# Query sum-of-squares moved to split F32R matmuls, plus a reworked schedule for loading x and for the first FFN tiles

A Trainium2 kernel in raw Bass, reviewed for correctness before it was run.

## The reference

~~~python
import jax, jax.numpy as jnp
from jax import lax
import numpy as np
D_MODEL = 1024
BATCH = 1
SEQ = 1024
DEPTH = 1
CONV_WIDTH = D_MODEL
CONV_K = 3
N_Q_HEADS = 16
N_KV_HEADS = 2
HEAD_DIM = 64
ATTN_WIDTH = N_Q_HEADS * HEAD_DIM
KV_WIDTH = N_KV_HEADS * HEAD_DIM
GROUP = N_Q_HEADS // N_KV_HEADS
WINDOW = 128
BLOCK = 128
PROJ_WIDTH = 3 * CONV_WIDTH + ATTN_WIDTH + 2 * KV_WIDTH
D_FF = 2816
FFN_RESIDUAL = 0.5
N_BRANCHES = 2
EPS = 1e-6
NEG_INF = -1e30
kernel_name = "hybrid_shortconv_swa_sink_macaron_block"
def rms_norm(x, w):
    xf = x.astype(jnp.float32)
    y = xf * lax.rsqrt(jnp.mean(xf * xf, axis=-1, keepdims=True) + EPS)
    return (y * w.astype(jnp.float32)).astype(x.dtype)
def swiglu(x, w_gate, w_up, w_down):
    return (jax.nn.silu(x @ w_gate) * (x @ w_up)) @ w_down
def causal_depthwise_conv(z, w):
    S = z.shape[1]
    zp = jnp.pad(z, ((0, 0), (CONV_K - 1, 0), (0, 0)))
    y = zp[:, 0:S] * w[0]
    for k in range(1, CONV_K):
        y = y + zp[:, k:k + S] * w[k]
    return y
def sliding_window_attention(q, k, v, sinks):
    B, S = q.shape[0], q.shape[1]
    nb = S // BLOCK
    qb = q.reshape(B, nb, BLOCK, N_KV_HEADS, GROUP, HEAD_DIM)
    pad = jnp.zeros((B, BLOCK, N_KV_HEADS, HEAD_DIM), k.dtype)
    kp = jnp.concatenate([pad, k], axis=1).reshape(B, nb + 1, BLOCK, N_KV_HEADS, HEAD_DIM)
    vp = jnp.concatenate([pad, v], axis=1).reshape(B, nb + 1, BLOCK, N_KV_HEADS, HEAD_DIM)
    kb = jnp.concatenate([kp[:, :-1], kp[:, 1:]], axis=2)
    vb = jnp.concatenate([vp[:, :-1], vp[:, 1:]], axis=2)
    scale = HEAD_DIM ** -0.5
    scores = jnp.einsum('bnqhgd,bnkhd->bnhgqk', qb, kb).astype(jnp.float32) * scale
    qpos = jnp.arange(BLOCK)[:, None] + BLOCK
    kpos = jnp.arange(2 * BLOCK)[None, :]
    band = (kpos <= qpos) & (qpos - kpos < WINDOW)
    not_pad = (jnp.arange(nb)[:, None, None] > 0) | (kpos[None] >= BLOCK)
    mask = band[None] & not_pad
    scores = jnp.where(mask[None, :, None, None], scores, NEG_INF)
    sink = sinks.astype(jnp.float32).reshape(N_KV_HEADS, GROUP)[None, None, :, :, None, None]
    sink = jnp.broadcast_to(sink, scores.shape[:-1] + (1,))
    probs = jax.nn.softmax(jnp.concatenate([scores, sink], axis=-1), axis=-1)[..., :-1]
    out = jnp.einsum('bnhgqk,bnkhd->bnqhgd', probs.astype(v.dtype), vb)
    return out.reshape(B, S, ATTN_WIDTH)
def setup_inputs(seed: int = 0) -> dict:
    key = jax.random.key(seed)
    ks = jax.random.split(key, 24)
    L, D = DEPTH, D_MODEL
    def w(k, shape, fan_in):
        return jax.random.normal(k, shape, jnp.float32) * fan_in ** -0.5
    def gain(k, shape):
        return 1.0 + 0.05 * jax.random.normal(k, shape, jnp.float32)
    return {
        "x": jax.random.normal(ks[0], (BATCH, SEQ, D), jnp.float32),
        "ffn1_norm": gain(ks[1], (L, D)),
        "ffn1_w_gate": w(ks[2], (L, D, D_FF), D),
        "ffn1_w_up": w(ks[3], (L, D, D_FF), D),
        "ffn1_w_down": w(ks[4], (L, D_FF, D), D_FF),
        "mix_norm": gain(ks[5], (L, D)),
        "w_in": w(ks[6], (L, D, PROJ_WIDTH), D),
        "conv_w": w(ks[7], (L, CONV_K, CONV_WIDTH), CONV_K),
        "q_norm": gain(ks[8], (L, HEAD_DIM)),
        "k_norm": gain(ks[9], (L, HEAD_DIM)),
        "sinks": 0.5 * jax.random.normal(ks[10], (L, N_Q_HEADS), jnp.float32),
        "w_conv_out": w(ks[11], (L, CONV_WIDTH, D), CONV_WIDTH),
        "w_attn_out": w(ks[12], (L, ATTN_WIDTH, D), ATTN_WIDTH),
        "w_branch_gate": w(ks[13], (L, D, N_BRANCHES * D), D),
        "b_branch_gate": 0.02 * jax.random.normal(ks[14], (L, N_BRANCHES * D), jnp.float32),
        "w_out": w(ks[15], (L, D, D), D),
        "ffn2_norm": gain(ks[16], (L, D)),
        "ffn2_w_gate": w(ks[17], (L, D, D_FF), D),
        "ffn2_w_up": w(ks[18], (L, D, D_FF), D),
        "ffn2_w_down": w(ks[19], (L, D_FF, D), D_FF),
    }
def reference(x, ffn1_norm, ffn1_w_gate, ffn1_w_up, ffn1_w_down, mix_norm, w_in, conv_w,
              q_norm, k_norm, sinks, w_conv_out, w_attn_out, w_branch_gate, b_branch_gate,
              w_out, ffn2_norm, ffn2_w_gate, ffn2_w_up, ffn2_w_down):
    B, S = x.shape[0], x.shape[1]
    for l in range(DEPTH):
        x = x + FFN_RESIDUAL * swiglu(rms_norm(x, ffn1_norm[l]), ffn1_w_gate[l], ffn1_w_up[l], ffn1_w_down[l])
        h = rms_norm(x, mix_norm[l])
        p = h @ w_in[l]
        c0 = 3 * CONV_WIDTH
        gb, gc, vc = jnp.split(p[..., :c0], 3, axis=-1)
        q = p[..., c0:c0 + ATTN_WIDTH].reshape(B, S, N_Q_HEADS, HEAD_DIM)
        k = p[..., c0 + ATTN_WIDTH:c0 + ATTN_WIDTH + KV_WIDTH].reshape(B, S, N_KV_HEADS, HEAD_DIM)
        v = p[..., c0 + ATTN_WIDTH + KV_WIDTH:].reshape(B, S, N_KV_HEADS, HEAD_DIM)
        y_conv = (gb * causal_depthwise_conv(gc * vc, conv_w[l])) @ w_conv_out[l]
        q = rms_norm(q, q_norm[l])
        k = rms_norm(k, k_norm[l])
        y_attn = sliding_window_attention(q, k, v, sinks[l]) @ w_attn_out[l]
        g = jax.nn.sigmoid(h @ w_branch_gate[l] + b_branch_gate[l]).reshape(B, S, N_BRANCHES, D_MODEL)
        merged = g[:, :, 0] * y_conv + g[:, :, 1] * y_attn
        x = x + merged @ w_out[l]
        x = x + FFN_RESIDUAL * swiglu(rms_norm(x, ffn2_norm[l]), ffn2_w_gate[l], ffn2_w_up[l], ffn2_w_down[l])
    return x
_drawn_inputs = setup_inputs
def setup_inputs(seed=0):
    import zlib
    import numpy as np
    out = dict(_drawn_inputs(seed))
    spreads = {}
    factors = {'q_norm': 8.0, 'k_norm': 8.0, 'sinks': 200.0, 'b_branch_gate': 8.0, 'ffn2_norm': 3.235}
    for name, (base, spread) in spreads.items():
        noise = np.random.default_rng([zlib.crc32(name.encode()), seed]).standard_normal(out[name].shape)
        drawn = base * np.exp(spread * noise) if base else spread * noise
        out[name] = __import__('jax').numpy.asarray(drawn.astype(out[name].dtype))
    for name, factor in factors.items():
        out[name] = (out[name] * factor).astype(out[name].dtype)
    return out
~~~

## The kernel before

This version passed the check below.

Parts that the change does not touch are left out, as marked.

~~~python
from contextlib import ExitStack
import concourse.bass as bass
from concourse import mybir
F32 = mybir.dt.float32
F32R = mybir.dt.float32r
ALU = mybir.AluOpType
ACT = mybir.ActivationFunctionType
AX_X = mybir.AxisListType.X
P = 128
T = 512
SLAB = 4
RING = 4
EPS = 1e-6
NEG = -1e30
C_MASK, C_IDENT, C_ONES, C_HALVES, C_SEL, C_END = 0, 384, 512, 640, 768, 770
class Shapes:
    def __init__(s, D, S, F, heads, kv_heads, hd):
        s.D, s.S, s.F, s.hd = D, S, F, hd
        s.DT, s.FT, s.CH = D // P, F // P, S // T
        s.QT = heads * hd // P
        s.BLK = T // P
        s.DS = s.DT // SLAB
# ... lines 23 to 34 left out
def block_program(nc, sh, x, slabs, consts, vectors, out):
    DT, FT, QT, DS, FS, CH, BLK = sh.DT, sh.FT, sh.QT, sh.DS, sh.FS, sh.CH, sh.BLK
    W = SLAB * P
    GROUPS = 4 * BLK
    LATE = 2
    KVR = BLK + 1
    V_NORM, V_CONV, V_BIAS, V_SINK, V_QN, V_KN = 0, 3 * DT, 6 * DT, 8 * DT, 8 * DT + 16, 8 * DT + 17
    SCALE = float(sh.hd) ** -0.5
    with ExitStack() as ctx:
        def sb(name, shape, dt=F32):
            return ctx.enter_context(nc.sbuf_tensor(name, shape, dt))
        def sem(name):
            return ctx.enter_context(nc.semaphore(name))
        bank = ctx.enter_context(nc.psum_tensor("bank", [P, 8, T], F32))
        SCORES, TRANS, STAT = 4, 6, 7
# ... lines 50 to 55 left out
        G = max(FT, 3 * DT)
        g_hi = sb("g_hi", [P, G, T], F32R)
        g_lo = sb("g_lo", [P, G, T], F32R)
        Y0, Q0, M0 = 0, DT, 2 * DT
        k_hi = sb("k_hi", [P, KVR, P], F32R)
        k_lo = sb("k_lo", [P, KVR, P], F32R)
        v_hi = sb("v_hi", [P, KVR, 3 * sh.hd], F32R)
        v_lo = sb("v_lo", [P, KVR, 3 * sh.hd], F32R)
        tmp = sb("tmp", [P, 4 * T + 8])
        sq = sb("sq", [P, 2, T])
        nt = sb("nt", [P, 3, T])
        rs = sb("rs", [P, T])
        rs2 = sb("rs2", [P, T])
        cst = sb("cst", [P, C_END])
        vec = sb("vec", [P, vectors.shape[1]])
        carry = sb("carry", [P, DT, 2])
        rq = sb("rq", [P, 2 * QT * BLK])
        mx = sb("mx", [P, 2, 4])
        shift = sb("shift", [P, 2, 4])
        esink = sb("esink", [P, 2, 4])
        den = sb("den", [P, 2, 4])
        def t_(j):
            return tmp[:, j * T:(j + 1) * T]
        z = tmp[:, 3 * T:4 * T + 2]
        ssq, var, root = nt[:, 0, :], nt[:, 1, :], nt[:, 2, :]
        sm = [sq[:, :, :].rearrange("p a b -> p (a b)"),
              nt[:, 0:2, :].rearrange("p a b -> p (a b)")]
        ident, ones = cst[:, C_IDENT:C_IDENT + P], cst[:, C_ONES:C_ONES + P]
        halves, sel = cst[:, C_HALVES:C_HALVES + P], cst[:, C_SEL:C_SEL + 2]
        raw_landed = [sem(f"raw_landed{j}") for j in range(RING)]
        w_hi_ready = sem("w_hi_ready")
        w_lo_ready = sem("w_lo_ready")
        multiplied = sem("multiplied")
        panel_read = sem("panel_read")
        const_landed = sem("const_landed")
        vec_landed = sem("vec_landed")
        x_loaded = [sem(f"x_loaded{m}") for m in range(DT)]
        stored = [sem(f"stored{j}") for j in range(4)]
        prep_hi = sem("prep_hi")
        squared = sem("squared")
        ssq_added = sem("ssq_added")
        h_ready = sem("h_ready")
        stat_done = sem("stat_done")
        var_ready = sem("var_ready")
        root_ready = sem("root_ready")
        silu_done = sem("silu_done")
        product = sem("product")
        hid_hi = sem("hid_hi")
        hid_ready = sem("hid_ready")
        k_squared = sem("k_squared")
        v_turned = sem("v_turned")
        k_scaled = sem("k_scaled")
        kv_hi = sem("kv_hi")
        kv_ready = sem("kv_ready")
        q_hi = sem("q_hi")
        q_ready = sem("q_ready")
        q_summed = sem("q_summed")
        rq_ready = sem("rq_ready")
        scored = sem("scored")
        scores_read = sem("scores_read")
        shifted = sem("shifted")
        exps_done = sem("exps_done")
        probs_ready = sem("probs_ready")
        turned = sem("turned")
        turned_hi = sem("turned_hi")
# ... lines 121 to 137 left out
        def panel0(c, phase):
            return c * sh.panels + sh.panel_at[phase]
        def prep0(c, stage):
            return (3 * c + stage) * DT
        def group(c, s):
# ... lines 143 to 152 left out
        def _(sp):
            sp.dma_start(vec[:, :], vectors).then_inc(vec_landed, 16)
            for c in range(CH):
                first = 1 if c == 0 else 0
                if c == 0:
                    for j in range(RING):
                        sp.dma_start(raw[:, j, :], slabs[j]).then_inc(raw_landed[j], 16)
                    sp.dma_start(cst[:, :], consts).then_inc(const_landed, 16)
                with sp.Fori(first, sh.slabs // RING) as i:
                    for j in range(RING):
                        sp.wait_ge(w_lo_ready, c * sh.slabs + j + 1 - RING + i * RING)
                        sp.dma_start(raw[:, j, :], slabs[i * RING + j]).then_inc(raw_landed[j], 16)
        @block.gpsimd
        def _(pool):
            with pool.Fori(0, CH * sh.slabs // RING) as i:
                for j in range(RING):
                    pool.wait_ge(w_hi_ready, i * RING + (j + 1))
                    nc.gpsimd.tensor_tensor(w_lo[:, j, :], raw[:, j, :], w_hi[:, j, :].bitcast(F32),
                                            ALU.subtract).then_inc(w_lo_ready, 1)
        @block.tensor
        def _(pe):
            def products(n0, off, nk, b, rhs, start, stop, ready=None):
                j = n0 % RING
                wait(pe, w_hi_ready, n0 + 1 + off)
# ... lines 177 to 184 left out
                for k in range(nk):
                    last = pe.matmul(bank[:, b, :], w_lo[:, j, k * P:(k + 1) * P], rhs(k)[0],
                                     start=False, stop=stop and k == nk - 1)
                last.then_inc(multiplied, 1)
            def panel(n0, noff, p0, poff, tiles, hi, lo, t0=0, ready=None, gaps=None):
                wait(pe, panel_read, p0 + 1 - 4 + poff)
                ns = -(-tiles // SLAB)
                for s in range(ns):
# ... lines 193 to 199 left out
            def sum_squares(r):
                pe.wait_ge(ssq_added, r)
                if r == DT:
                    pe.wait_ge(const_landed, 16)
                pe.matmul(bank[:, STAT, :], ones, ssq, start=True, stop=True).then_inc(stat_done, 1)
            def ffn(c, w):
                n, p = slab0(c, f"up{w}"), panel0(c, f"up{w}")
                r = prep0(c, 2 * w)
                def body(f0, off):
                    for j in range(4):
                        first = f0 == 0 and j == 0
                        panel(n + (2 * f0 + j) * DS, 2 * DS * off, p + 2 * f0 + j, 2 * off, DT, h_hi, h_lo,
                              ready=(lambda k: (h_ready, r + k + 1)) if first else None)
                        if first:
                            sum_squares(r + DT)
                body(0, 0)
                with pe.Fori(0, FT // 2 - 1) as i:
                    body(2, i * 2)
                residual(c, f"down{w}", FT, g_hi, g_lo, 0, hid_ready, (2 * c + w) * FT)
            def residual(c, phase, tiles, hi, lo, t0, sem_, base):
                ns = -(-tiles // SLAB)
                n, p = slab0(c, phase), panel0(c, phase)
                with pe.Fori(0, DT // 4) as i:
                    for j in range(4):
                        panel(n + j * ns, i * (4 * ns), p + j, i * 4, tiles, hi, lo, t0,
                              ready=(lambda k: (sem_, base + k + 1)) if j == 0 else None)
            def q_sum(c, t):
                pe.wait_ge(q_hi, c * QT + t + 1)
                if t == 0:
                    pe.wait_ge(var_ready, 5 * c + 3)
                for b in range(BLK):
                    col = b * 2 * QT + 2 * t
                    last = pe.matmul(bank[:, STAT, col:col + 2], sq[:, t % 2, b * P:(b + 1) * P], sel,
                                     start=True, stop=True)
                last.then_inc(q_summed, 1)
            def scores(c, s):
                g, n, pos, _ = group(c, s)
                a, nb = c * GROUPS + s, len(pos)
                wait(pe, scores_read, a)
                if s == 0:
                    pe.wait_ge(kv_ready, 2 * c + 2)
                    pe.wait_ge(q_ready, (c + 1) * QT)
                ks = slice(pos[0], pos[-1] + 1, pos[-1] - pos[0] or 1)
                for j in range(2):
                    for q, k, start in ((g_hi, k_hi, True), (g_hi, k_lo, False), (g_lo, k_hi, False)):
                        for kv in range(2):
                            rows = slice(sh.hd * kv, sh.hd * (kv + 1))
                            last = pe.matmul(bank[:, SCORES + kv, 2 * j * P:(2 * j + nb) * P],
                                             q[rows, Q0 + g + j, n * P:(n + 1) * P], k[rows, ks, :],
                                             start=start, stop=q is g_lo)
                last.then_inc(scored, 1)
            def turn(c, s, w):
                a, at = c * GROUPS + s, turns_before(c, s) + w
# ... lines 253 to 257 left out
                for h in range(4):
                    last = pe.transpose(bank[:, TRANS, h * P:(h + 1) * P],
                                        sm[s % 2][:, (2 * h + w) * P:(2 * h + w + 1) * P], ident)
                last.then_inc(turned, 1)
            def weigh(c, s):
                g, n, pos, _ = group(c, s)
# ... lines 264 to 268 left out
                for kv, w in terms:
# ... lines 270 to 275 left out
                    last = pe.matmul(o, vl, ph, start=False, stop=(kv, w) == terms[-1])
                last.then_inc(weighed, 1)
            def attention_gap(c, s):
                k, part = (s - LATE) // 3, (s - LATE) % 3
# ... lines 280 to 290 left out
            def mixer(c):
# ... lines 292 to 297 left out
                for t in range(QT):
                    panel(n + t * DS, 0, p + t, 0, DT, h_hi, h_lo)
                    if t == 1:
                        wait(pe, kv_ready, 2 * c)
                        if c:
                            pe.wait_ge(turned_ready, turns_before(c, 0))
                        pe.wait_ge(panel_read, panel0(c, "kv") + 2)
                        for b in range(BLK):
                            last = pe.transpose(bank[:, TRANS, b * P:(b + 1) * P],
                                                tmp[:, T + b * P:T + (b + 1) * P], ident)
                        last.then_inc(v_turned, 1)
                        pe.wait_ge(k_squared, c + 1)
                        pe.matmul(bank[:, STAT, :], halves, root, start=True, stop=True)\
# ... lines 311 to 320 left out
                n, p = slab0(c, "merge"), panel0(c, "merge")
                def merge(m0, off, tail=False):
                    for j, (hi, lo, t0) in enumerate([(h_hi, h_lo, 0), (h_hi, h_lo, 0),
                                                      (g_hi, g_lo, Y0), (g_hi, g_lo, Q0)]):
# ... lines 325 to 340 left out
        def _(act):
            total = CH * sh.slabs
            def split(n0, off, final=False):
                j = n0 % RING
                if n0 >= total and final:
                    return
                wait(act, multiplied, n0 + 1 - RING + off)
                act.wait_ge(raw_landed[j], 16 * (n0 // RING + 1) + off * (16 // RING))
                nc.scalar.activation(w_hi[:, j, :], raw[:, j, :], ACT.Copy).then_inc(w_hi_ready, 1)
            def prep(c, stage, m0, off, j):
                r = prep0(c, stage) + m0
                wait(act, ssq_added, r - 1 + off)
                m = off + m0
                nc.scalar.activation(h_hi[:, m, :], res[:, m, :], ACT.Copy,
                                     scale=vec[:, bass.ds(V_NORM + stage * DT + m, 1)])\
                  .then_inc(prep_hi, 1)
                nc.scalar.activation(sq[:, j % 2, :], res[:, m, :], ACT.Square).then_inc(squared, 1)
            def square_root(e):
                act.wait_ge(var_ready, e + 1)
                if e % 5 == 3:
                    nc.scalar.activation(root[:, 0:2 * QT * BLK], var[:, 0:2 * QT * BLK], ACT.Sqrt)\
                      .then_inc(root_ready, 1)
                else:
                    nc.scalar.activation(root, var, ACT.Sqrt).then_inc(root_ready, 1)
            def load_x(c, m):
                act.dma_start(res[:, m, :], x[c, m]).then_inc(x_loaded[m], 16)
            def ffn(c, w):
                n, p, fb = slab0(c, f"up{w}"), panel0(c, f"up{w}"), (2 * c + w) * FT
                ahead = RING - 1
                def body(f0, off):
                    for j in range(2):
                        f = f0 + j
                        for s in range(DS):
                            split(n + 2 * f * DS + s + ahead, off * (2 * DS))
                        if f == 0:
                            square_root(5 * c + 4 * w)
                        act.wait_ge(panel_read, p + 2 * f + 1 + off * 2)
                        nc.scalar.activation(t_(j), t_(j), ACT.Silu).then_inc(silu_done, 1)
                        for s in range(DS):
                            split(n + (2 * f + 1) * DS + s + ahead, off * (2 * DS))
                        act.wait_ge(product, fb + f + 1 + off)
                        nc.scalar.activation(g_hi[:, off + f, :], t_(2 + j), ACT.Copy).then_inc(hid_hi, 1)
                body(0, 0)
                with act.Fori(0, FT // 2 - 1) as i:
                    body(2, i * 2)
                if w == 0:
                    residual(c, "down0", FS, 1)
                else:
                    output(c)
            def residual(c, phase, ns, stage):
                n, p = slab0(c, phase), panel0(c, phase)
                with act.Fori(0, DT // 4) as i:
                    for j in range(4):
                        for s in range(ns):
                            split(n + j * ns + s + RING - 1, i * (4 * ns))
                        act.wait_ge(panel_read, p + j + 1 + i * 4)
                        prep(c, stage, j, i * 4, j)
            def output(c):
                n, p = slab0(c, "down1"), panel0(c, "down1")
                more = c + 1 < CH
                for m in range(DT):
                    for s in range(FS):
                        split(n + m * FS + s + RING - 1, 0, True)
                    if more and m:
                        act.wait_ge(x_loaded[m - 1], 16 * (c + 2))
                        prep(c + 1, 0, m - 1, 0, (m - 1) % 4)
                    act.wait_ge(panel_read, p + m + 1)
                    if more:
                        load_x(c + 1, m)
                    act.dma_start(out[c, m], t_(m % 4)).then_inc(stored[m % 4], 16)
                if more:
                    act.wait_ge(x_loaded[DT - 1], 16 * (c + 2))
                    prep(c + 1, 0, DT - 1, 0, 3)
            def exps(c, s):
                b, pos = s % 2, group(c, s)[2]
                act.wait_ge(shifted, c * GROUPS + s + 1)
                for h in range(4):
                    v = sm[b][:, 2 * h * P:(2 * h + len(pos)) * P]
                    nc.scalar.activation(v, v, ACT.Exp, bias=shift[:, b, h:h + 1],
                                         accum_out=den[:, b, h:h + 1])
                nc.scalar.activation(esink[:, b, :], esink[:, b, :], ACT.Exp).then_inc(exps_done, 1)
            def turn_hi(c, s, w):
                act.wait_ge(turned, turns_before(c, s) + w + 1)
                nc.scalar.activation(g_hi[:, M0 + w, :], bank[:, TRANS, :], ACT.Copy).then_inc(turned_hi, 1)
            def weigh_hi(c, s):
                g, n = group(c, s)[:2]
                act.wait_ge(weighed, c * GROUPS + s + 1)
                nc.scalar.activation(g_hi[:, Q0 + g:Q0 + g + 2, n * P:(n + 1) * P],
                                     bank[:, STAT, 0:2 * P].rearrange("p (h q) -> p h q", h=2), ACT.Copy)\
                  .then_inc(o_hi, 1)
            def conv_hi(c, m):
                act.wait_ge(conv_sum, c * DT + m + 1)
                nc.scalar.activation(g_hi[:, Y0 + m, :], t_(2), ACT.Copy).then_inc(y_hi, 1)
            def attention_gap(c, s):
                if s % (3 * DS) == 1 and s > 1:
# ... lines 436 to 448 left out
            def mixer(c):
# ... lines 450 to 453 left out
                for s in range(DS):
                    split(n + DS + s + RING - 1, 0)
                at = (c * BLK + 1) % KVR
                assert at + BLK <= KVR
                n, p = slab0(c, "q"), panel0(c, "q")
                for t in range(QT):
                    for s in range(DS):
                        split(n + t * DS + s + RING - 1, 0)
                    if t == 0:
                        act.wait_ge(panel_read, p - 1)
                        nc.scalar.activation(root, t_(0), ACT.Square).then_inc(k_squared, 1)
                    act.wait_ge(panel_read, p + t + 1)
                    if t >= 2:
                        act.wait_ge(q_summed, c * QT + t - 1)
                    nc.scalar.activation(sq[:, t % 2, :], t_(2 + t % 2), ACT.Square)
                    nc.scalar.activation(g_hi[:, Q0 + t, :], t_(2 + t % 2), ACT.Copy,
                                         scale=vec[:, V_QN:V_QN + 1]).then_inc(q_hi, 1)
                    if t == 1:
                        act.wait_ge(v_turned, c + 1)
                        nc.scalar.activation(
                            v_hi[:, at:at + BLK, :].rearrange("p b (k d) -> p b k d", k=3)[:, :, 0::2, :],
                            bank[:, TRANS, :].rearrange("p (b k d) -> p b k d", b=BLK, k=2), ACT.Copy)\
                          .then_inc(kv_hi, 1)
                        square_root(5 * c + 2)
                    if t == 4:
                        act.wait_ge(k_scaled, c + 1)
                        nc.scalar.activation(k_hi[:, at:at + BLK, :],
                                             t_(0).rearrange("p (b d) -> p b d", b=BLK), ACT.Copy,
                                             scale=vec[:, V_KN:V_KN + 1]).then_inc(kv_hi, 1)
                n = slab0(c, "conv")
                for s in range(3 * DT * DS):
# ... lines 485 to 488 left out
                n, p = slab0(c, "merge"), panel0(c, "merge")
                def merge(m0, off, tail=False):
                    for j in range(4):
                        for s in range(DS):
                            split(n + (4 * m0 + j) * DS + s + RING - 1, off * (4 * DS))
                            if tail and j < 3:
                                attention_gap(c, (3 * DT + j) * DS + s)
                        if j < 2:
                            act.wait_ge(panel_read, p + 4 * m0 + j + 1 + off * 4)
                            nc.scalar.activation(t_(j), t_(j), ACT.Sigmoid,
                                                 bias=vec[:, bass.ds(V_BIAS + j * DT + m0 + off, 1)])\
                              .then_inc(gate_done, 1)
                    act.wait_ge(merged, c * DT + m0 + 1 + off)
                    nc.scalar.activation(g_hi[:, off + (M0 + m0), :], t_(2), ACT.Copy).then_inc(merged_hi, 1)
                merge(0, 0, tail=True)
                with act.Fori(0, DT - 1) as i:
                    merge(1, i)
                residual(c, "out", DS, 2)
            for m in range(DT):
                load_x(0, m)
            split(0, 0)
            act.wait_ge(vec_landed, 16)
            for m in range(DT):
                act.wait_ge(x_loaded[m], 16)
                prep(0, 0, m, 0, m % 4)
                if m < RING - 2:
                    split(m + 1, 0)
            for c in range(CH):
                ffn(c, 0)
                mixer(c)
                ffn(c, 1)
            for j in range(4):
                act.wait_ge(stored[j], 16 * CH * DT // 4)
        @block.vector
        def _(dve):
            steps = [0]
            def settle(ins):
                steps[0] += 1
                ins.then_inc(dve_step, 1)
                dve.wait_ge(dve_step, steps[0])
            def prep(c, stage, m0, off, j):
                r, m = prep0(c, stage) + m0, off + m0
                dve.wait_ge(prep_hi, r + 1 + off)
                nc.vector.scalar_tensor_tensor(
                    out=h_lo[:, m, :], in0=res[:, m, :], scalar=vec[:, bass.ds(V_NORM + stage * DT + m, 1)],
                    in1=h_hi[:, m, :].bitcast(F32), op0=ALU.mult, op1=ALU.subtract).then_inc(h_ready, 1)
                dve.wait_ge(squared, r + 1 + off)
                if m0 == 0 and isinstance(off, int):
                    nc.vector.tensor_copy(ssq, sq[:, j % 2, :]).then_inc(ssq_added, 1)
                else:
                    wait(dve, ssq_added, r + off)
                    nc.vector.tensor_tensor(ssq, ssq, sq[:, j % 2, :], ALU.add).then_inc(ssq_added, 1)
            def rsqrt(e, dst, count, cols=T, scale=None):
                v, r, y = var[:, 0:cols], root[:, 0:cols], nt[:, 0, 0:cols]
                nc.vector.tensor_scalar(v, bank[:, STAT, 0:cols], 1.0 / count, EPS, ALU.mult, ALU.add)\
                  .then_inc(var_ready, 1)
                dve.wait_ge(root_ready, e + 1)
# ... lines 546 to 552 left out
            def scaled(n, noff, p0, dst, poff=0):
                dve.wait_ge(multiplied, n + noff)
                return nc.vector.tensor_tensor(dst, bank[:, p0 % 4, :], rs[:, :], ALU.mult)\
                    .then_inc(panel_read, 1)
            def hidden_lo(fb, f0, off, j):
                dve.wait_ge(hid_hi, fb + f0 + 1 + off)
                nc.vector.tensor_tensor(g_lo[:, off + f0, :], t_(2 + j), g_hi[:, off + f0, :].bitcast(F32),
                                        ALU.subtract).then_inc(hid_ready, 1)
            def ffn(c, w):
                n, p, fb = slab0(c, f"up{w}"), panel0(c, f"up{w}"), (2 * c + w) * FT
                dve.wait_ge(stat_done, 4 * c + (1 if w == 0 else 4))
                rsqrt(5 * c + 4 * w, rs[:, :], sh.D)
                def body(f0, off):
                    for j in range(2):
                        f = f0 + j
# ... lines 568 to 570 left out
                        scaled(n + (2 * f + 2) * DS, off * (2 * DS), p + 2 * f + 1, t_(2 + j))
                        dve.wait_ge(silu_done, fb + f + 1 + off)
                        dve.wait_ge(panel_read, p + 2 * f + 2 + off * 2)
                        nc.vector.tensor_tensor(t_(2 + j), t_(j), t_(2 + j), ALU.mult).then_inc(product, 1)
                body(0, 0)
                with dve.Fori(0, FT // 2 - 1) as i:
                    body(2, i * 2)
                hidden_lo(fb, FT - 1, 0, 1)
                if w == 0:
                    residual(c, "down0", FS, 1, 0.5)
                else:
                    output(c)
            def residual(c, phase, ns, stage, factor):
                n, p = slab0(c, phase), panel0(c, phase)
                def body(m0, off, first=False):
                    for j in range(4):
                        dve.wait_ge(multiplied, n + (m0 + j + 1) * ns + off * ns)
                        m = off + (m0 + j)
                        nc.vector.scalar_tensor_tensor(out=res[:, m, :], in0=bank[:, (p + j) % 4, :],
                                                       scalar=factor, in1=res[:, m, :], op0=ALU.mult,
                                                       op1=ALU.add).then_inc(panel_read, 1)
                        if m0 + j:
                            prep(c, stage, m0 + j - 1, off, (j - 1) % 4)
                body(0, 0)
                with dve.Fori(0, DT // 4 - 1) as i:
                    body(4, i * 4)
                prep(c, stage, DT - 1, 0, 3)
            def output(c):
                n, p = slab0(c, "down1"), panel0(c, "down1")
                more = c + 1 < CH
                for m in range(DT):
                    if more and m:
                        prep(c + 1, 0, m - 1, 0, (m - 1) % 4)
                    dve.wait_ge(multiplied, n + (m + 1) * FS)
                    wait(dve, stored[m % 4], 16 * (c * DT // 4 + m // 4))
                    nc.vector.scalar_tensor_tensor(out=t_(m % 4), in0=bank[:, (p + m) % 4, :], scalar=0.5,
                                                   in1=res[:, m, :], op0=ALU.mult, op1=ALU.add)\
                      .then_inc(panel_read, 1)
                if more:
                    prep(c + 1, 0, DT - 1, 0, 3)
                    for j in range(4):
                        dve.wait_ge(stored[j], 16 * (c + 1) * DT // 4)
            def mask_and_max(c, s):
                g, n, pos, mask = group(c, s)
                b, nb = s % 2, len(pos)
                dve.wait_ge(scored, c * GROUPS + s + 1)
                for h in range(4):
                    col = n * 2 * QT + 2 * (g + h % 2) + h // 2
                    last = nc.vector.scalar_tensor_tensor(
                        out=sm[b][:, 2 * h * P:(2 * h + nb) * P],
                        in0=bank[:, SCORES + h // 2, h % 2 * 2 * P:(h % 2 * 2 + nb) * P],
                        scalar=rq[:, col:col + 1], in1=cst[:, C_MASK + mask:C_MASK + mask + nb * P],
                        op0=ALU.mult, op1=ALU.add)
                last.then_inc(scores_read, 1)
                dve.wait_ge(scores_read, c * GROUPS + s + 1)
                sink = vec[:, V_SINK:V_SINK + 2 * QT].rearrange("p (k t) -> p k t", k=2)[:, :, g:g + 2]
# ... lines 627 to 630 left out
                nc.vector.tensor_scalar(shift[:, b, :], mx[:, b, :], -1.0, None, ALU.mult)
                nc.vector.tensor_tensor(e, sink, m, ALU.subtract).then_inc(shifted, 1)
            def normalize(c, s):
                b, nb = s % 2, len(group(c, s)[2])
# ... lines 635 to 637 left out
                for h in range(4):
                    v = sm[b][:, 2 * h * P:(2 * h + nb) * P]
                    last = nc.vector.tensor_scalar(v, v, mx[:, b, h:h + 1], None, ALU.mult)
                last.then_inc(probs_ready, 1)
            def turn_lo(c, s, w):
                dve.wait_ge(turned_hi, turns_before(c, s) + w + 1)
                nc.vector.tensor_tensor(g_lo[:, M0 + w, :], bank[:, TRANS, :], g_hi[:, M0 + w, :].bitcast(F32),
                                        ALU.subtract).then_inc(turned_ready, 1)
            def weigh_lo(c, s):
                g, n = group(c, s)[:2]
                dve.wait_ge(o_hi, c * GROUPS + s + 1)
                at = (slice(None), slice(Q0 + g, Q0 + g + 2), slice(n * P, (n + 1) * P))
                nc.vector.tensor_tensor(g_lo[at], bank[:, STAT, 0:2 * P].rearrange("p (h q) -> p h q", h=2),
                                        g_hi[at].bitcast(F32), ALU.subtract).then_inc(o_ready, 1)
            def conv_c(c, m, n, p):
                dve.wait_ge(multiplied, n + (3 * m + 1) * DS)
                nc.vector.tensor_tensor(t_(0), bank[:, (p + 3 * m) % 4, :], rs2[:, :], ALU.mult)\
                  .then_inc(panel_read, 1)
            def conv_v(c, m, n, p):
                if c:
# ... lines 658 to 660 left out
                dve.wait_ge(multiplied, n + (3 * m + 2) * DS)
                dve.wait_ge(panel_read, p + 3 * m + 1)
                nc.vector.tensor_tensor(z[:, 2:T + 2], bank[:, (p + 3 * m + 1) % 4, :], t_(0), ALU.mult)\
                  .then_inc(panel_read, 1)
                dve.wait_ge(panel_read, p + 3 * m + 2)
                nc.vector.tensor_copy(carry[:, m, :], z[:, T:T + 2])
            def conv_taps(m):
# ... lines 668 to 672 left out
            def conv_b(c, m, n, p):
                scaled(n + (3 * m + 3) * DS, 0, p + 3 * m + 2, t_(2))
                dve.wait_ge(panel_read, p + 3 * m + 3)
                nc.vector.tensor_tensor(t_(2), t_(1), t_(2), ALU.mult).then_inc(conv_sum, 1)
            def conv_lo(c, m):
                dve.wait_ge(y_hi, c * DT + m + 1)
                nc.vector.tensor_tensor(g_lo[:, Y0 + m, :], t_(2), g_hi[:, Y0 + m, :].bitcast(F32),
                                        ALU.subtract).then_inc(y_ready, 1)
            def attention_tail(c, s, part):
                if s < 0:
                    return
# ... lines 684 to 690 left out
            def mixer(c):
                n, p = slab0(c, "kv"), panel0(c, "kv")
                dve.wait_ge(stat_done, 4 * c + 2)
                rsqrt(5 * c + 1, rs[:, :], sh.D)
                settle(nc.vector.tensor_tensor(rs2[:, :], rs[:, :], rs[:, :], ALU.mult))
                scaled(n + DS, 0, p, t_(0))
                scaled(n + 2 * DS, 0, p + 1, t_(1))
                at = (c * BLK + 1) % KVR
                nq, pq = slab0(c, "q"), panel0(c, "q")
                def query_lo(t):
                    dve.wait_ge(q_hi, c * QT + t + 1)
                    nc.vector.scalar_tensor_tensor(
                        out=g_lo[:, Q0 + t, :], in0=t_(2 + t % 2), scalar=vec[:, V_QN:V_QN + 1],
                        in1=g_hi[:, Q0 + t, :].bitcast(F32), op0=ALU.mult, op1=ALU.subtract).then_inc(q_ready, 1)
                for t in range(QT):
                    if t >= 2:
                        query_lo(t - 2)
                        dve.wait_ge(q_ready, c * QT + t - 1)
                    scaled(nq + (t + 1) * DS, 0, pq + t, t_(2 + t % 2))
                    if t == 1:
                        dve.wait_ge(kv_hi, 2 * c + 1)
                        nc.vector.tensor_tensor(
                            v_lo[:, at:at + BLK, :].rearrange("p b (k d) -> p b k d", k=3)[:, :, 0::2, :],
                            bank[:, TRANS, :].rearrange("p (b k d) -> p b k d", b=BLK, k=2),
                            v_hi[:, at:at + BLK, :].rearrange("p b (k d) -> p b k d", k=3)[:, :, 0::2, :]
                            .bitcast(F32), ALU.subtract).then_inc(kv_ready, 1)
                        dve.wait_ge(stat_done, 4 * c + 3)
                        rsqrt(5 * c + 2, var, sh.hd)
                        nc.vector.tensor_tensor(t_(0), t_(0), var, ALU.mult).then_inc(k_scaled, 1)
                    if t == 5:
                        dve.wait_ge(kv_hi, 2 * c + 2)
                        nc.vector.scalar_tensor_tensor(
                            out=k_lo[:, at:at + BLK, :], in0=t_(0).rearrange("p (b d) -> p b d", b=BLK),
                            scalar=vec[:, V_KN:V_KN + 1], in1=k_hi[:, at:at + BLK, :].bitcast(F32),
                            op0=ALU.mult, op1=ALU.subtract).then_inc(kv_ready, 1)
                query_lo(QT - 2)
                query_lo(QT - 1)
                dve.wait_ge(q_summed, (c + 1) * QT)
                rsqrt(5 * c + 3, rq[:, :], sh.hd, cols=2 * QT * BLK, scale=SCALE)
                n, p = slab0(c, "conv"), panel0(c, "conv")
# ... lines 731 to 754 left out
                def merge(m0, off):
# ... lines 756 to 768 left out
                    for j in range(2):
                        dve.wait_ge(gate_done, 2 * (c * DT + m0) + j + 1 + off * 2)
                        dve.wait_ge(multiplied, n + (4 * m0 + 3 + j) * DS + sl)
                        nc.vector.tensor_tensor(t_(2 + j), bank[:, (p + 2 + j) % 4, :], t_(j), ALU.mult)\
                          .then_inc(panel_read, 1)
                    dve.wait_ge(panel_read, p + 4 * m0 + 4 + off * 4)
                    nc.vector.tensor_tensor(t_(2), t_(2), t_(3), ALU.add).then_inc(merged, 1)
                merge(0, 0)
# ... lines 777 to 789 left out
def kernel(**inputs):
# ... lines 791 to 795 left out
    S, D = x.shape
    F = a["ffn1_w_gate"].shape[-1]
# ... lines 798 to 828 left out
    vectors = np.concatenate(
        [column(a[k][0]) for k in ("ffn1_norm", "mix_norm", "ffn2_norm")]
        + [a["conv_w"][0].reshape(3, -1, P).transpose(2, 1, 0).reshape(P, -1), column(a["b_branch_gate"][0]),
           np.broadcast_to(a["sinks"][0], (P, heads)),
           np.tile(a["q_norm"][0], 2)[:, None], np.tile(a["k_norm"][0], 2)[:, None]], axis=1)
# ... lines 834 to 843 left out
    aps = [nc.dram_tensor(k, v.shape, mybir.dt.from_np(v.dtype), kind="ExternalInput").ap()
           for k, v in arrays.items()]
    out = nc.dram_tensor("out_t", xt.shape, F32, kind="ExternalOutput").ap()
# ... lines 847 to 851 left out
~~~

## The change

The query norm's sum of squares leaves the plain fp32 matmul. ACT and DVE split each square into F32R high and low parts in the idle `M0` slots of `g_hi`/`g_lo`, and PE multiplies both parts by an F32R copy of the selector. The first chunk of x arrives in three batched DMAs. The next chunk's last x tile is loaded early into the idle `rs2`, so its norm preparation finishes before the last output tile. At the start of each FFN, ACT does more weight splits before the first SiLU, so PE is kept fed while the RMS statistic is computed.

~~~diff
--- before.py
+++ after.py
@@ -66,8 +66,9 @@
         nt = sb("nt", [P, 3, T])
         rs = sb("rs", [P, T])
         rs2 = sb("rs2", [P, T])
         cst = sb("cst", [P, C_END])
+        sel_r = sb("sel_r", [P, 2], F32R)
         vec = sb("vec", [P, vectors.shape[1]])
         carry = sb("carry", [P, DT, 2])
         rq = sb("rq", [P, 2 * QT * BLK])
         mx = sb("mx", [P, 2, 4])
@@ -88,9 +89,11 @@
         multiplied = sem("multiplied")
         panel_read = sem("panel_read")
         const_landed = sem("const_landed")
         vec_landed = sem("vec_landed")
+        x_first = [sem(f"x_first{j}") for j in range(3)]
         x_loaded = [sem(f"x_loaded{m}") for m in range(DT)]
+        x_early = sem("x_early")
         stored = [sem(f"stored{j}") for j in range(4)]
         prep_hi = sem("prep_hi")
         squared = sem("squared")
         ssq_added = sem("ssq_added")
@@ -107,8 +110,12 @@
         k_scaled = sem("k_scaled")
         kv_hi = sem("kv_hi")
         kv_ready = sem("kv_ready")
         q_hi = sem("q_hi")
+        q_squared = sem("q_squared")
+        q_squares_hi = sem("q_squares_hi")
+        q_squares = sem("q_squares")
+        selector = sem("selector")
         q_ready = sem("q_ready")
         q_summed = sem("q_summed")
         rq_ready = sem("rq_ready")
         scored = sem("scored")
@@ -223,15 +230,17 @@
                     for j in range(4):
                         panel(n + j * ns, i * (4 * ns), p + j, i * 4, tiles, hi, lo, t0,
                               ready=(lambda k: (sem_, base + k + 1)) if j == 0 else None)
             def q_sum(c, t):
-                pe.wait_ge(q_hi, c * QT + t + 1)
+                pe.wait_ge(q_squares, c * QT + t + 1)
                 if t == 0:
+                    pe.wait_ge(selector, 1)
                     pe.wait_ge(var_ready, 5 * c + 3)
                 for b in range(BLK):
                     col = b * 2 * QT + 2 * t
-                    last = pe.matmul(bank[:, STAT, col:col + 2], sq[:, t % 2, b * P:(b + 1) * P], sel,
-                                     start=True, stop=True)
+                    for part in (g_hi, g_lo):
+                        last = pe.matmul(bank[:, STAT, col:col + 2], part[:, M0 + t, b * P:(b + 1) * P],
+                                         sel_r[:, :], start=part is g_hi, stop=part is g_lo)
                 last.then_inc(q_summed, 1)
             def scores(c, s):
                 g, n, pos, _ = group(c, s)
                 a, nb = c * GROUPS + s, len(pos)
@@ -346,16 +355,17 @@
                     return
                 wait(act, multiplied, n0 + 1 - RING + off)
                 act.wait_ge(raw_landed[j], 16 * (n0 // RING + 1) + off * (16 // RING))
                 nc.scalar.activation(w_hi[:, j, :], raw[:, j, :], ACT.Copy).then_inc(w_hi_ready, 1)
-            def prep(c, stage, m0, off, j):
+            def prep(c, stage, m0, off, j, src=None):
                 r = prep0(c, stage) + m0
                 wait(act, ssq_added, r - 1 + off)
                 m = off + m0
-                nc.scalar.activation(h_hi[:, m, :], res[:, m, :], ACT.Copy,
+                src = res[:, m, :] if src is None else src
+                nc.scalar.activation(h_hi[:, m, :], src, ACT.Copy,
                                      scale=vec[:, bass.ds(V_NORM + stage * DT + m, 1)])\
                   .then_inc(prep_hi, 1)
-                nc.scalar.activation(sq[:, j % 2, :], res[:, m, :], ACT.Square).then_inc(squared, 1)
+                nc.scalar.activation(sq[:, j % 2, :], src, ACT.Square).then_inc(squared, 1)
             def square_root(e):
                 act.wait_ge(var_ready, e + 1)
                 if e % 5 == 3:
                     nc.scalar.activation(root[:, 0:2 * QT * BLK], var[:, 0:2 * QT * BLK], ACT.Sqrt)\
@@ -363,25 +373,42 @@
                 else:
                     nc.scalar.activation(root, var, ACT.Sqrt).then_inc(root_ready, 1)
             def load_x(c, m):
                 act.dma_start(res[:, m, :], x[c, m]).then_inc(x_loaded[m], 16)
+            def load_early(c):
+                act.dma_start(rs2[:, :], x[c, DT - 1]).then_inc(x_early, 16)
             def ffn(c, w):
                 n, p, fb = slab0(c, f"up{w}"), panel0(c, f"up{w}"), (2 * c + w) * FT
                 ahead = RING - 1
                 def body(f0, off):
                     for j in range(2):
                         f = f0 + j
                         for s in range(DS):
                             split(n + 2 * f * DS + s + ahead, off * (2 * DS))
-                        if f == 0:
-                            square_root(5 * c + 4 * w)
                         act.wait_ge(panel_read, p + 2 * f + 1 + off * 2)
                         nc.scalar.activation(t_(j), t_(j), ACT.Silu).then_inc(silu_done, 1)
                         for s in range(DS):
                             split(n + (2 * f + 1) * DS + s + ahead, off * (2 * DS))
                         act.wait_ge(product, fb + f + 1 + off)
                         nc.scalar.activation(g_hi[:, off + f, :], t_(2 + j), ACT.Copy).then_inc(hid_hi, 1)
-                body(0, 0)
+                def splits(f, k):
+                    for s in range(DS):
+                        split(n + (2 * f + k) * DS + s + ahead, 0)
+                def silu(f):
+                    act.wait_ge(panel_read, p + 2 * f + 1)
+                    nc.scalar.activation(t_(f), t_(f), ACT.Silu).then_inc(silu_done, 1)
+                def hidden_hi(f):
+                    act.wait_ge(product, fb + f + 1)
+                    nc.scalar.activation(g_hi[:, f, :], t_(2 + f), ACT.Copy).then_inc(hid_hi, 1)
+                splits(0, 0)
+                square_root(5 * c + 4 * w)
+                splits(0, 1)
+                splits(1, 0)
+                silu(0)
+                hidden_hi(0)
+                splits(1, 1)
+                silu(1)
+                hidden_hi(1)
                 with act.Fori(0, FT // 2 - 1) as i:
                     body(2, i * 2)
                 if w == 0:
                     residual(c, "down0", FS, 1)
@@ -397,21 +424,23 @@
                         prep(c, stage, j, i * 4, j)
             def output(c):
                 n, p = slab0(c, "down1"), panel0(c, "down1")
                 more = c + 1 < CH
+                if more:
+                    load_early(c + 1)
                 for m in range(DT):
                     for s in range(FS):
                         split(n + m * FS + s + RING - 1, 0, True)
                     if more and m:
-                        act.wait_ge(x_loaded[m - 1], 16 * (c + 2))
+                        act.wait_ge(x_loaded[m - 1], 16 * (c + 1))
                         prep(c + 1, 0, m - 1, 0, (m - 1) % 4)
+                    if more and m == DT - 1:
+                        act.wait_ge(x_early, 16 * (c + 1))
+                        prep(c + 1, 0, m, 0, m % 4, rs2[:, :])
                     act.wait_ge(panel_read, p + m + 1)
                     if more:
                         load_x(c + 1, m)
                     act.dma_start(out[c, m], t_(m % 4)).then_inc(stored[m % 4], 16)
-                if more:
-                    act.wait_ge(x_loaded[DT - 1], 16 * (c + 2))
-                    prep(c + 1, 0, DT - 1, 0, 3)
             def exps(c, s):
                 b, pos = s % 2, group(c, s)[2]
                 act.wait_ge(shifted, c * GROUPS + s + 1)
                 for h in range(4):
@@ -463,12 +492,14 @@
                         act.wait_ge(panel_read, p - 1)
                         nc.scalar.activation(root, t_(0), ACT.Square).then_inc(k_squared, 1)
                     act.wait_ge(panel_read, p + t + 1)
                     if t >= 2:
-                        act.wait_ge(q_summed, c * QT + t - 1)
-                    nc.scalar.activation(sq[:, t % 2, :], t_(2 + t % 2), ACT.Square)
+                        act.wait_ge(q_squares, c * QT + t - 1)
+                    nc.scalar.activation(sq[:, t % 2, :], t_(2 + t % 2), ACT.Square).then_inc(q_squared, 1)
                     nc.scalar.activation(g_hi[:, Q0 + t, :], t_(2 + t % 2), ACT.Copy,
                                          scale=vec[:, V_QN:V_QN + 1]).then_inc(q_hi, 1)
+                    act.wait_ge(q_squared, c * QT + t + 1)
+                    nc.scalar.activation(g_hi[:, M0 + t, :], sq[:, t % 2, :], ACT.Copy).then_inc(q_squares_hi, 1)
                     if t == 1:
                         act.wait_ge(v_turned, c + 1)
                         nc.scalar.activation(
                             v_hi[:, at:at + BLK, :].rearrange("p b (k d) -> p b k d", k=3)[:, :, 0::2, :],
@@ -503,17 +534,21 @@
                 merge(0, 0, tail=True)
                 with act.Fori(0, DT - 1) as i:
                     merge(1, i)
                 residual(c, "out", DS, 2)
-            for m in range(DT):
-                load_x(0, m)
+            lots = [(0, 2), (2, 5), (5, DT)]
+            for j, (m, e) in enumerate(lots):
+                act.dma_start(res[:, m:e, :], x[0, m:e].rearrange("t p n -> p t n")).then_inc(x_first[j], 16)
             split(0, 0)
             act.wait_ge(vec_landed, 16)
-            for m in range(DT):
-                act.wait_ge(x_loaded[m], 16)
-                prep(0, 0, m, 0, m % 4)
-                if m < RING - 2:
-                    split(m + 1, 0)
+            for j, (m0, e) in enumerate(lots):
+                act.wait_ge(x_first[j], 16)
+                for m in range(m0, e):
+                    prep(0, 0, m, 0, m % 4)
+                    if m < RING - 2:
+                        split(m + 1, 0)
+            act.wait_ge(const_landed, 16)
+            nc.scalar.activation(sel_r[:, :], sel, ACT.Copy).then_inc(selector, 1)
             for c in range(CH):
                 ffn(c, 0)
                 mixer(c)
                 ffn(c, 1)
@@ -525,13 +560,13 @@
             def settle(ins):
                 steps[0] += 1
                 ins.then_inc(dve_step, 1)
                 dve.wait_ge(dve_step, steps[0])
-            def prep(c, stage, m0, off, j):
+            def prep(c, stage, m0, off, j, src=None):
                 r, m = prep0(c, stage) + m0, off + m0
                 dve.wait_ge(prep_hi, r + 1 + off)
                 nc.vector.scalar_tensor_tensor(
-                    out=h_lo[:, m, :], in0=res[:, m, :], scalar=vec[:, bass.ds(V_NORM + stage * DT + m, 1)],
+                    out=h_lo[:, m, :], in0=res[:, m, :] if src is None else src, scalar=vec[:, bass.ds(V_NORM + stage * DT + m, 1)],
                     in1=h_hi[:, m, :].bitcast(F32), op0=ALU.mult, op1=ALU.subtract).then_inc(h_ready, 1)
                 dve.wait_ge(squared, r + 1 + off)
                 if m0 == 0 and isinstance(off, int):
                     nc.vector.tensor_copy(ssq, sq[:, j % 2, :]).then_inc(ssq_added, 1)
@@ -581,9 +616,11 @@
                 else:
                     output(c)
             def residual(c, phase, ns, stage, factor):
                 n, p = slab0(c, phase), panel0(c, phase)
-                def body(m0, off, first=False):
+                if c and stage == 1:
+                    dve.wait_ge(x_loaded[DT - 1], 16 * c)
+                def body(m0, off):
                     for j in range(4):
                         dve.wait_ge(multiplied, n + (m0 + j + 1) * ns + off * ns)
                         m = off + (m0 + j)
                         nc.vector.scalar_tensor_tensor(out=res[:, m, :], in0=bank[:, (p + j) % 4, :],
@@ -600,15 +637,16 @@
                 more = c + 1 < CH
                 for m in range(DT):
                     if more and m:
                         prep(c + 1, 0, m - 1, 0, (m - 1) % 4)
+                    if more and m == DT - 1:
+                        prep(c + 1, 0, m, 0, m % 4, rs2[:, :])
                     dve.wait_ge(multiplied, n + (m + 1) * FS)
                     wait(dve, stored[m % 4], 16 * (c * DT // 4 + m // 4))
                     nc.vector.scalar_tensor_tensor(out=t_(m % 4), in0=bank[:, (p + m) % 4, :], scalar=0.5,
                                                    in1=res[:, m, :], op0=ALU.mult, op1=ALU.add)\
                       .then_inc(panel_read, 1)
                 if more:
-                    prep(c + 1, 0, DT - 1, 0, 3)
                     for j in range(4):
                         dve.wait_ge(stored[j], 16 * (c + 1) * DT // 4)
             def mask_and_max(c, s):
                 g, n, pos, mask = group(c, s)
@@ -701,8 +739,12 @@
                     dve.wait_ge(q_hi, c * QT + t + 1)
                     nc.vector.scalar_tensor_tensor(
                         out=g_lo[:, Q0 + t, :], in0=t_(2 + t % 2), scalar=vec[:, V_QN:V_QN + 1],
                         in1=g_hi[:, Q0 + t, :].bitcast(F32), op0=ALU.mult, op1=ALU.subtract).then_inc(q_ready, 1)
+                    dve.wait_ge(q_squares_hi, c * QT + t + 1)
+                    nc.vector.tensor_tensor(g_lo[:, M0 + t, :], sq[:, t % 2, :],
+                                            g_hi[:, M0 + t, :].bitcast(F32), ALU.subtract)\
+                      .then_inc(q_squares, 1)
                 for t in range(QT):
                     if t >= 2:
                         query_lo(t - 2)
                         dve.wait_ge(q_ready, c * QT + t - 1)
~~~

## The check

The check is the build for the chip, then a run in the instruction-level simulator with its race detector on. The run must end, and the outputs must be finite and agree with the reference within bounds. The ways it can end:

A. it passes
B. a data race: two accesses to the same memory (SBUF, PSUM or DRAM) that nothing orders, a PSUM bank conflict among them
C. a semaphore race: a wait that different increments can meet, or an increment or clear that is not ordered with a wait and can change what the wait sees
D. deadlock or hang: instructions wait on each other for ever, whether the build finds the cycle, the simulator stops, or the run times out
E. NaN or inf turns up in an output or on the way
F. wrong values: finite, but they differ from the reference by more than the check allows
G. a read of memory that was never written or still holds another tile's data, or an access out of bounds
H. the build refuses the kernel: no space, an operand or instruction that the hardware rules do not allow, or a check of the builder such as low-precision accumulation
I. the chip stops the program with an error

## The review, before the run

Numbers used: DT=8, FT=22, CH=2, QT=8, DS=2, RING=4, G=24, M0=16.

**Query squares.** `M0 + t` reaches 23, inside G=24. Those slots last held FFN hidden tiles read by `down0`. ACT writes them after `panel_read >= p + t + 1`, and PE runs its panels in order, so those reads are finished.
- RAW on `sq`: ACT waits `q_squared` at `c*QT + t + 1` before its Copy.
- DVE waits `q_squares_hi` before the subtract. PE waits `q_squares`, which covers both halves.
- WAR on `sq[t % 2]`: ACT waits `q_squares >= c*QT + t - 1`, which means tile t-2 was subtracted. That subtract itself followed ACT's Copy.
- PE no longer reads `sq` in `q_sum`. Its later use as `sm[0]` follows DVE's `q_squares_hi` waits.
- `turn_hi`/`turn_lo` reuse `M0 + w` only after DVE's `q_summed >= (c+1)*QT`. ACT is ordered behind that through `shifted`.

**Deadlock around `q_sum`.** `q_squares` for tile t comes from `query_lo(t)`, at the start of DVE trip t+2 or after the loop. `q_sum(t)` must therefore follow panel t+1 on PE. The call sites are not shown. `q_sum(0)` already waits `var_ready >= 5*c + 3`, which needs DVE trip 1 and so panel 1. A lag of one or two panels works. The last tile needs only panel 7, and `query_lo(QT - 1)` precedes DVE's own `q_summed` wait. ACT's splits in trip t need only the first slab of panel t.

**PSUM.** Each two-column group is hi with start, then lo with stop, and closes before the next start in STAT. A start clears written bits but not data, as the Trainium skill's PSUM page states, so earlier columns survive. DVE reads STAT only after every `q_summed`.

**Selector.** `sel_r` is written once after `const_landed`, and PE waits `selector`. The matmul has two F32R operands and an even, contiguous two-column output. Two columns is narrower than the other visible F32R products, so a builder rule is a small risk.

**x loading.** The three lots cover tiles 0–7, each with its own semaphore. ACT waits before `prep`, and DVE follows through `prep_hi`. `x_loaded[m]` now receives only chunk 1's 16, and the waits became `16 * (c + 1)` with c=0.

**`rs2` as staging.** Its visible readers are in mixer 0 on DVE. ACT issues `load_early` after FFN waits on later DVE work. ACT waits `x_early`. DVE waits `prep_hi` and `squared` before mixer 1 rewrites `rs2`.

**Tile 7 of `res`.** DVE reads the old value in the m=7 output step. ACT reloads it only after `panel_read >= p + 8`. The next reader is the chunk 1 `down0` residual, guarded by `dve.wait_ge(x_loaded[DT - 1], 16 * c)`.
- Both engines run prep 6 then 7 before output tile 7, using `sq[0]` then `sq[1]`. `h_ready` and `ssq_added` keep their order.
- Prep 7 overwrites `h_hi`/`h_lo` while `down1` runs, but `down1` reads only `g_hi`/`g_lo`.

**FFN prologue.** Splits still run in order: n+3 through n+10. `splits(1, 0)` waits for multiplied n+4 and n+5. PE reaches those without a new `panel_read`, since panel j waits only for p+j-3. The square root still precedes the splits that need panel 1, so DVE's `root_ready` wait ends. `silu(0)`, `hidden_hi(0)`, `silu(1)` keep the order DVE expects.

**Space and numerics.** The visible tiles plus inferred weight and activation buffers come to about 211.3 KB of about 213 KB; `sel_r` adds 8 bytes per partition. The hi/lo split keeps near-fp32 precision in the squares, and selector values 0 and 1 are exact.

Least trust goes to `pe.wait_ge(q_squares, c * QT + t + 1)`, because its safety rests on the unseen lag of `q_sum`. The older `var_ready` wait supports that lag.

A 88%, B 4%, C 1%, D 3%, E 0.5%, F 1.5%, G 0.5%, H 1.5%, I 0%.

Forecast: A

## The result

The version passed the check.

## Which parts matter

Each of these was run through the same check:

- the change without its part at lines 401 to 471 (from `for m in range(DT):`) of the kernel before: deadlocked ("DeadlockException: Deadlock detected! / simulate(): machine quiescent with 7 timeline(s) still parked — deadlock: /   core 0 I-10191: parked on SemWait { wait: SyncWait { sync_type: semaphore, id: 144, ant_name: Some("q_squares_hi"), wait_mode: sem_ge_imm, wait_value: Some(1), wait_reg: None }, receive_overhead_ns: 7 }")

## Why

**The q-squares handshake.** One left-out run bears on this. With the change at lines 401 to 471 removed, the run deadlocked on `"q_squares_hi"`, `wait_value: Some(1)`.
- In code order, the producer belongs in ACT's `mixer` at trip t=0: `nc.scalar.activation(g_hi[:, M0 + t, :], sq[:, t % 2, :], ACT.Copy).then_inc(q_squares_hi, 1)`. It was gone.
- The waiter is DVE in `query_lo(0)`, called at trip t=2: `dve.wait_ge(q_squares_hi, c * QT + t + 1)`, which is 1 for c=0 and t=0. DVE was therefore waiting for ACT.
- By the code, PE's `q_sum(0)` then waits for `q_squares`, which DVE raises only after that wait. ACT's old line `act.wait_ge(q_summed, c * QT + t - 1)` at trip t=2 waits for PE. The message prints only one of the seven parked timelines, so these two are read from the code.

In the full version ACT gives one increment per query tile, and the waits count to `c * QT + t + 1`. From t=2 on, ACT reuses `sq[:, t % 2, :]` only after `act.wait_ge(q_squares, c * QT + t - 1)`, when DVE has subtracted tile t-2. PE waits for `q_squares`, which DVE raises after both halves exist. Dropping ACT's `q_squares` wait would leave that rewrite resting on `panel_read`, which a later DVE instruction raises and not the subtract itself; whether the check would accept that was not run.

**STAT.** For each block the high matmul starts and the low one stops before the next start. The Trainium skill's PSUM page says a start clears written bits over the bank and keeps the data, so finished columns survive. Two groups left open at once would lose a partial sum (not run).

**Tile 7 of x.** Chunk 1's prep reads tile 7 from `rs2`, so `prep_hi` no longer tells DVE that the reload of `res` has landed. The line `dve.wait_ge(x_loaded[DT - 1], 16 * c)` does. Without it, no wait on the reload's own semaphore would stand between that DMA and the chunk 1 `down0` residual's read of `res` (not run).

**`rs2`.** The visible code has DVE finish with it in mixer 0. ACT issues `load_early` in `output(0)`, after waits on later DVE work. Mixer 1 rewrites it on DVE, after prep 7's `prep_hi` and `squared` waits.

**x counts.** Chunk 0 arrives on `x_first`, so each `x_loaded[m]` reaches only 16. Old waits of `16 * (c + 2)` would ask for 32 in `output(0)` and never end. The left-out run carries this mismatch, but its reported wait lies in mixer 0, before `output(0)`, so it does not test it.

**FFN prologue.** `square_root` comes before `silu(0)`. In the opposite order, ACT would wait for `panel_read` while DVE, earlier in its own code, waits for `root_ready`: a deadlock (not run). The splits moved ahead reach n+10 and wait for multiplied n+7, the first slab of panel 3. Of `panel_read`, that panel asks for no more than p.

**Not settled.** The call sites of `q_sum` are not printed, so its lag behind the panels is inferred from the pass and the older `var_ready` wait. The x loading, `rs2` and the prologue have no run of their own.

## On a chip

Nothing shown gives a run on a chip, so neither the F32R rounding there nor any gain in time is established. On x arrival, the code gives each in-flight lot its own `x_first` semaphore, which is the arrangement the Trainium skill's DMA page asks for.

## The review in hindsight

The forecast of A was right. The deciding step was following the squares through all three engines: ACT's `q_squares_hi`, DVE's subtract, then PE's `q_squares`, with the `sq` reuse guarded two tiles back. The left-out run parks on a link of that chain, with the value that `c * QT + t + 1` gives for the first tile.

It also found what `dve.wait_ge(x_loaded[DT - 1], 16 * c)` guards and recounted `x_loaded` to 16. No run above tests those two separately. Its doubt about `q_sum`'s lag was fair, because the call sites are left out, and the pass removes it as a cause of failure. The flagged builder risk of a two-column F32R matmul did not come true either. One detail was loose: FFN hidden tiles fill slots 0 to 21 of `g_hi` (FT=22), so slots 22 and 23 did not last hold FFN tiles. In chunk 1 they last held the merged tiles of mixer 0. The conclusion does not change.

## What to carry to other kernels

When an operand that one engine read directly becomes a chain through other engines, list each new semaphore with its producer and count increments against waits. In the left-out run such a producer was among the lines removed, and the machine stopped with seven timelines parked. When two matmul groups use one PSUM bank and quadrant, check that each group closes before the next start, since a start clears the written bits there but keeps the data. Where a wait is meant for an earlier DMA while a later one may be in flight, give each its own semaphore, because a shared count can be met before the earlier transfer has fully landed.
